# A change to a kernel

A Trainium2 kernel in Tile. Each change is traced through the code before it is run; then its result is given, and at the end why.

## The inputs

From the reference program:

~~~python
D_MODEL = 1024
BATCH = 1
SEQ = 512
DEPTH = 1
D_MIX = D_MODEL
D_PLE = 256
DA = D_MIX // 2
HA = 4
DA_V = DA // HA
DA_QK = DA_V // 2
DB = D_MIX - DA
HB = 16
DB_H = DB // HB
D_IN = 3 * DA + 3 * DB
GRID_W = 64
WIN_R = 8
WIN_C = 16
Q_COLS = 16
K_COLS = 32
ROPE_THETA = 10000.0
EPS = 1e-6
Q_BLOCK = 128
NEG = -1e30
N_GROUPS = 4
EXPERTS_PER_GROUP = 8
N_EXPERTS = N_GROUPS * EXPERTS_PER_GROUP
TOP_K = 2
D_EXPERT = 512
MOE_BLOCK = 128
DEPTH_2 = 2
CTX_LEN = 256
NORM_EPS = 1e-6
N_MIXERS = 2
GQA_HEADS = 16
GQA_KV_HEADS = 4
GQA_GROUP = GQA_HEADS // GQA_KV_HEADS
GQA_HEAD_DIM = 64
GQA_WIDTH = GQA_HEADS * GQA_HEAD_DIM
GQA_KV_WIDTH = GQA_KV_HEADS * GQA_HEAD_DIM
GQA_IN_COLS = 2 * GQA_KV_WIDTH + 2 * GQA_WIDTH
GQA_CTX_COLS = 2 * GQA_KV_WIDTH
MLA_HEADS = 16
MLA_NOPE = 64
MLA_ROPE = 32
MLA_V = 64
MLA_Q_LORA = 384
MLA_KV_LORA = 256
MLA_WIDTH = MLA_HEADS * MLA_V
MLA_CTX_COLS = MLA_KV_LORA + MLA_ROPE
MLA_IN_COLS = MLA_CTX_COLS + MLA_Q_LORA + MLA_WIDTH
def setup_inputs(seed=0):
    out = dict(first_inputs(seed))
    for name, value in second_inputs(seed + 1).items():
        if name != "x":
            out[name + "_2"] = value
    return out
def setup_inputs(seed=0):
    import zlib
    import numpy as np
    out = dict(_drawn_inputs(seed))
    spreads = {}
    factors = {'g_qa': 3.269,
     'g_ka': 3.58,
     'lam_k2': 8.0,
     'g_qb': 8.0,
     'g_kb': 8.0,
     'rpb': 2.919,
     'g_plg': 8.0,
     'g_ple': 6.802,
     'ctx_2': 7.205,
     'c_ctx_2': 2.834,
     'l0_b_mod_2': 8.0,
     'l0_norm_2': 8.0,
     'l0_q_norm_2': 8.0,
     'l0_k_norm_2': 8.0,
     'l1_b_mod_2': 8.0,
     'l1_norm_2': 8.0,
     'l1_kv_a_norm_2': 8.0,
     'l1_q_a_norm_2': 8.0,
     'l1_w_q_b_2': 4.831,
     'l1_q_norm_2': 8.0,
     'l1_k_nope_norm_2': 8.0,
     'l1_k_rope_norm_2': 8.0}
    for name, (base, spread) in spreads.items():
        noise = np.random.default_rng([zlib.crc32(name.encode()), seed]).standard_normal(out[name].shape)
        drawn = base * np.exp(spread * noise) if base else spread * noise
        out[name] = __import__('jax').numpy.asarray(drawn.astype(out[name].dtype))
    for name, factor in factors.items():
        out[name] = (out[name] * factor).astype(out[name].dtype)
    return out
~~~

## The kernel

This version passes the check below. Parts that the changes do not touch are left out, as marked.

~~~python
import math
from contextlib import ExitStack
from itertools import chain
import concourse.bass as bass
import concourse.tile as tile
from concourse import mybir
from concourse.bass import ds
from concourse.masks import make_identity
from concourse._compat import with_exitstack
F32 = mybir.dt.float32
F32R = mybir.dt.float32r
BF16 = mybir.dt.bfloat16
I32 = mybir.dt.int32
U32 = mybir.dt.uint32
AF = mybir.ActivationFunctionType
OP = mybir.AluOpType
AX = mybir.AxisListType
PSUM = bass.MemoryType.PSUM
DRAM = bass.MemoryType.DRAM
P = 128
S = 512
NC4 = S // P
D = 1024
L = 256
E = 32
FE = 512
SLOT = 64
NBLK = 48
EPS = 1e-6
NEG = -1e30
N_X, N_RAW, N_W, N_Y, N_K, N_2 = 8, 4, 11, 14, 6, 12
LAG_D, LAG_N, LAG_C, LAG_G, LAG_M = 2, 2, 1, 2, 2
PREP_LEAD = 2
# ... lines 34 to 40 stand in the diff
        self.t = tiles
    def hi(self, k, c):
        return self.t[c][0][:, k]
    def lo(self, k, c):
        return self.t[c][1][:, k]
class ByFeat:
    def __init__(self, tiles, per):
        self.t, self.per = tiles, per
    def hik(self, k):
        return self.t[k // self.per][:, 0, k % self.per]
    def lok(self, k):
        return self.t[k // self.per][:, 1, k % self.per]
    def hi(self, k, c):
        return self.hik(k)[:, c * P:(c + 1) * P]
    def lo(self, k, c):
        return self.lok(k)[:, c * P:(c + 1) * P]
@with_exitstack
def block_kernel(ctx: ExitStack, tc: tile.TileContext, I, out, dbg=None):
    nc = tc.nc
    dbg = dbg or (lambda name, ap: None)
    cst = ctx.enter_context(tc.tile_pool(name="cst", bufs=1))
    pool = {t: ctx.enter_context(tc.tile_pool(name=t, bufs=n)) for t, n in
            (("px", N_X), ("praw", N_RAW), ("pw", N_W), ("py", N_Y), ("pk", N_K), ("p2", N_2))}
    sm = ctx.enter_context(tc.tile_pool(name="sm", bufs=2))
    dr = ctx.enter_context(tc.tile_pool(name="dr", bufs=1, space=DRAM))
    psS = ctx.enter_context(tc.tile_pool(name="psS", bufs=2, space=PSUM))
    psT = ctx.enter_context(tc.tile_pool(name="psT", bufs=2, space=PSUM))
    psD = ctx.enter_context(tc.tile_pool(name="psD", bufs=2, space=PSUM))
    def allocator(p):
        def f(shape, dt=F32, name=p):
            return pool[p].tile(shape, dt, name=name, tag=p)
        return f
    XT, RAW, W, Y, K3, T2 = (allocator(p) for p in pool)
    def SM(shape, tag, dt=F32, bufs=2):
        return sm.tile(shape, dt, name=tag, tag=tag, bufs=bufs)
    def S2():
        return psS.tile([P, 2, 512], F32, name="s2", tag="s2")
    def T1(dt=F32):
        return psT.tile([P, 512], dt, name="t1", tag="t1")
    def D1(dt=F32):
        return psD.tile([P, 512], dt, name="d1", tag="d1")
    def TP(dt=F32):
        return (D1 if beside[0] else T1)(dt)
    beside = [False]
    def ap_of(src, offset, dims):
        return bass.AP(tensor=src.tensor, offset=src.offset + offset, ap=dims)
    def row_bc(src, n, offset=0):
        return ap_of(src, offset, [[0, P], [1, n]])
    def load(dst, src):
        nc.sync.dma_start(dst, src)
    store = load
    def load_row(t, src, n, offset=0):
        load(t[0:1], ap_of(src, offset, [[n, 1], [1, n]]))
        def spread():
            for o in range(0, n, 512):
                m = min(512, n - o)
                ps = T1()[:, :m]
                mm(ps, ones_row, t[0:1, o:o + m], True, True)
                copy(t[:, o:o + m], ps)
        return spread
    def rows(c):
# ... lines 102 to 107 left out
    held = dict.fromkeys(eng, 0.0)
    def busy(**us):
        for e, t in us.items():
# ... lines 111 to 114 left out
    def share(**us):
        e = min(us, key=lambda e: held[e] + us[e])
        busy(**{e: us[e]})
# ... lines 118 to 120 left out
    def copy(o, i, on=("act", "dve")):
        us = dict(act=0.06 + 0.83 * kcols(o), dve=0.07 + 1.04 * kcols(o))
        e = share(**{n: us[n] for n in on})
# ... lines 124 to 139 left out
        for _ in range(3):
# ... lines 141 to 144 left out
    class Dense:
        def __init__(self, view, nk, ranges, X=None, ntc=NC4, evac=None, ps=None, place=()):
            self.view, self.nk, self.ranges, self.X, self.ntc, self.evac = view, nk, ranges, X, ntc, evac
            self.place, self.fine, self.solo = list(place), 0, None
            self.ncol = sum(n for _, n in ranges)
            self.raw, self.sp, self.ps = [], [], ps or D1
        def load(self, n=None):
            while 2 * len(self.raw) < self.nk and n != 0:
                k0 = 2 * len(self.raw)
                kn = min(2, self.nk - k0)
# ... lines 155 to 159 left out
                self.raw.append(t)
                n = n and n - 1
            return self
        def split(self, n=None):
            while len(self.sp) < len(self.raw) and n != 0:
# ... lines 165 to 172 left out
                else:
                    t = (self.place.pop(0) if self.place else W)(list(src.shape), F32R, name="whi")
# ... lines 175 to 177 left out
                if self.solo or len(self.sp) < self.fine:
                    lo = [(self.solo or K3)([P, self.ncol], F32R, name="wlo") for _ in range(kn)]
                    for k, t in enumerate(lo):
                        e.tensor_tensor(t, src[:, k], hi[k].bitcast(F32), op=OP.subtract)
                else:
                    t = (self.place.pop(0) if self.place else W)(list(src.shape), F32R, name="wlo")
                    e.tensor_tensor(t, src, whole.bitcast(F32), op=OP.subtract)
                    lo = [t[:, k] for k in range(kn)]
                self.sp.append((hi, lo))
                n = n and n - 1
            return self
        def chunk(self, c):
            o = self.ps()[:, :self.ncol]
            X, nk = self.X, self.nk
            for k in range(nk):
# ... lines 193 to 195 left out
                mm(o, X.lo(k, c), hi, False, k == nk - 1)
            self.evac(c, o)
    lo_flip, lo_mod = [0], [1]
    def run_blocks(ds_, done=None, nxt=()):
        for _ in blocks(ds_, done, nxt):
            pass
    def blocks(ds_, done=None, nxt=()):
        q = list(ds_) + list(nxt)
        q[0].load().split()
        for i, d in enumerate(ds_):
            n = q[i + 1] if i + 1 < len(q) else None
            for c in range(d.ntc):
# ... lines 208 to 210 left out
                yield
            if done:
                done(i)
                yield
    def run_groups(make, step=None):
        for _ in group_steps(make):
# ... lines 217 to 227 left out
    def group_steps(make):
# ... lines 229 to 237 left out
        cur = make[0]()
        for f in cur[0]:
            f()
        for i in range(len(make)):
            _, n, st, end, lag = cur
            nxt = make[i + 1]() if i + 1 < len(make) else None
            prep = ahead(nxt[0]) if nxt else []
            per = -(-len(prep) // max(1, n - 1))
            for c in range(n):
                if lag > 1:
                    advance(lag - 1)
                st[0](c)
                def values(st=st, c=c, end=end if c == n - 1 else None):
                    st[2](c)
                    if end:
                        end()
                late.append((lambda st=st, c=c: st[1](c), values))
                if lag == 1:
                    advance(lag)
                for f in prep[:per]:
                    f()
                prep = prep[per:]
                yield
            cur = nxt
        while pos[1] < len(late):
            if pos[0] < len(late):
                late[pos[0]][0]()
                pos[0] += 1
            if pos[0] - pos[1] > 1 or pos[0] == len(late):
                late[pos[1]][1]()
                pos[1] += 1
    def prepared(make, others, first):
        for _ in range(first):
            next(others, None)
        prep, *rest = make()
        for f in ahead(prep):
            f()
            next(others, None)
        return lambda: ([], *rest)
    def ahead(prep):
        runs = []
        for f in prep:
            if f.__name__ == "stage":
                runs.append([[f], []])
            else:
                runs[-1][1].append(f)
        out = []
        for i in range(len(runs) + PREP_LEAD):
            if i < len(runs):
                out += runs[i][0]
            if i >= PREP_LEAD:
                out += runs[i - PREP_LEAD][1]
        return out
    def make_X(y, nk, dst=None):
        hi, lo = dst or (XT([P, nk, P], F32R, name=s) for s in ("Xhi", "Xlo"))
        for k0 in range(0, nk, 4):
            kn = min(4, nk - k0)
            ps = T1()
            for k in range(kn):
                tr(ps[:, k * P:(k + 1) * P], y[:, k0 + k::nk])
            pv = ps[:, :kn * P].rearrange("p (k t) -> p k t", k=kn)
            nc.scalar.copy(hi[:, k0:k0 + kn], pv)
            sub_lo(lo[:, k0:k0 + kn], pv, hi[:, k0:k0 + kn])
        return hi, lo
    def make_Xs(ys, nk):
        per = 1024 // (nk * P)
        X = []
        for c, y in enumerate(ys):
            if c % per == 0:
                t = [Y([P, min(per, len(ys) - c), nk, P], F32R, name=s) for s in ("Xhi", "Xlo")]
            X.append(make_X(y, nk, [u[:, c % per] for u in t]))
        return ByTok(X)
    def row_norm(x, n):
        ssq = SM([P, 1], "ssq1", bufs=4)
        nc.scalar.activation(junk[:, :n], x, AF.Square, accum_out=ssq)
        return rsq(ssq, 1, 1.0 / n)
    def scaled(y, x, r, g):
        nc.vector.scalar_tensor_tensor(y, x, r, g, op0=OP.mult, op1=OP.mult)
    def bcast_h(g, nh):
        return g[:, None, :].to_broadcast([P, nh, g.shape[-1]])
    def rope(y, A, Bt, q):
        nh, d = y.shape[1], y.shape[2]
        t = T2([P, nh, d], name="rope_t")
        Bb = bcast_h(Bt, nh)
        for a in range(0, d, 2 * q):
            nc.gpsimd.tensor_tensor(t[:, :, a:a + q], y[:, :, a + q:a + 2 * q], Bb[:, :, a:a + q], op=OP.mult)
            nc.gpsimd.tensor_tensor(t[:, :, a + q:a + 2 * q], y[:, :, a:a + q], Bb[:, :, a + q:a + 2 * q], op=OP.mult)
        nc.vector.tensor_tensor(y, y, bcast_h(A, nh), op=OP.mult)
        nc.vector.tensor_tensor(y, y, t, op=OP.add)
    def head_norm(dst, nh, d, view, finish, other=None, tag="pssq", gain=None):
        st = {}
        def evac(c, ps):
            if c == 0:
                st["ssq"] = SM([P, NC4, nh], tag + str(nh), bufs=2)
            st["n"] = c + 1
            pv, y = view(ps), dst(c)
            nc.scalar.copy(y, pv)
            if other:
                other(c, ps)
            sq = T2([P, nh, d], name="sq")
            nc.scalar.activation(sq, y, AF.Square)
            nc.vector.tensor_reduce(st["ssq"][:, c], sq, op=OP.add, axis=AX.X)
        def done():
            n = st["n"]
            r = rsq(st["ssq"][:, :n].rearrange("p c h -> p (c h)"), n * nh, 1.0 / d)
            r = r.rearrange("p (c h) -> p c h", c=n)
            for c in range(n):
                y = dst(c)
                o = 0
                if gain is not None:
                    o = gain.shape[-1]
                    for h in range(nh):
                        scaled(y[:, h, :o], y[:, h, :o], r[:, c, h:h + 1], gain)
                if o < d:
                    nc.vector.tensor_tensor(y[:, :, o:], y[:, :, o:],
                                            r[:, c].unsqueeze(2).to_broadcast([P, nh, d - o]), op=OP.mult)
                if finish:
                    finish(c, y)
        return evac, done
    def stack(dst, src, ntc, view=None, high=None):
        for c0 in range(0, ntc, 4):
            cn = min(4, ntc - c0)
            ps = TP(F32R)
            for c in range(cn):
                x = src(c0 + c)
                n = x.shape[1]
                tr(ps[:n, c * P:(c + 1) * P], x)
            ps = ps[:n, :cn * P].bitcast(F32)
            if view:
                copy(*view(dst, ps))
            else:
                copy(dst[:, c0 * P:(c0 + cn) * P], ps)
            if high is not None:
                copy(high[:, c0 * P:(c0 + cn) * P], ps[64:])
# ... lines 372 to 394 left out
    def attn_pair(ntc, nk, prep, scores, v, gate, OT, k_out, lag):
        nkc, n = nk // P, ntc * P
# ... lines 397 to 399 left out
        def A(c):
            pr = []
            st = SM([P, 2], "ast", bufs=6)
            s2 = S2() if nk <= 512 else None
            for h in range(2):
                ps = s2[:, h, :nk] if nk <= 512 else S2().rearrange("p a k -> p (a k)")[:, 1024 - nk:]
                scores(h, c, ps)
                nc.vector.tensor_reduce(st[:, h:h + 1], ps, op=OP.max, axis=AX.X, negate=True)
                p = ((W, RAW)[h] if nk > 512 else T2)([P, nk], name="pr")
                nc.scalar.activation(p, ps, AF.Exp, bias=st[:, h:h + 1],
                                     accum_out=sums[:, c, h:h + 1])
                pr.append(p)
            busy(act=1.7 * nk / 768, dve=1.75 * nk / 768)
            prs[c] = pr
        def turn(c):
            pr = prs.pop(c)
            PT.append([T2([P, 4, P], name="PT") for _ in range(2 * nkc // 4)])
# ... lines 417 to 421 left out
        def values(c):
            if not po:
                po.append(D1())
# ... lines 425 to 429 left out
        def turn_two(c):
            if c % 2 == 0:
                return
            if not PT:
                PT.extend(W([P, 2, n], name="PT") for _ in range(nkc))
# ... lines 435 to 441 left out
        def values_all(c):
            if c < ntc - 1:
                return
            po.append(D1())
# ... lines 446 to 448 left out
        if nk > 512:
# ... lines 450 to 469 left out
    def split_stack(dst, parts, ntc, dup, alloc=None, outs=None):
        alloc = alloc or (T2 if ntc <= 4 else K3)
        d = parts[0].shape[-1]
        r = P // d
        tiles = []
        def stage():
            tiles.append(alloc([P, ntc, r, d], F32R, name="stg"))
# ... lines 477 to 494 left out
        for i, of in ((2, hi), (3, lo))[:t.shape[-2] - 2]:
            e = share(act=0.1 + 0.83 * kcols(x), dve=0.07 + 0.5 * kcols(x))
            (e.copy if e is nc.scalar else e.tensor_copy)(at(i), at(of).bitcast(F32))
    def segments(nk):
        return [(0, nk)] if nk <= 512 else [(0, nk - 512), (nk - 512, 512)]
    def qk_scores(q, k, nk, kr=None):
        def f(h, c, ps):
            for o, n in segments(nk):
                ops = [(q[h][0], b) for b in k[h]]
                if kr is not None:
                    ops.append((q[h][1], kr))
# ... lines 506 to 526 left out
    def mod_steps(cv):
# ... lines 528 to 533 left out
        yield
        for l in range(2):
# ... lines 536 to 540 left out
            for b in range(6):
                ps = D1()
                for j in range(4):
# ... lines 544 to 548 left out
                    if n < 48:
                        ring.append(ask(n))
                nc.vector.tensor_tensor(ms[:, b], ps[:, :P], bm[:, b], op=OP.add)
                if b < 5:
                    yield
# ... lines 554 to 556 left out
            yield
# ... lines 558 to 566 left out
    def gqa_kv(X, ntc, yk, v, fin, ps=None, gain=None):
        evac, done = head_norm(lambda c: yk[:, c], 4, 64, heads4(0, 256, 64), fin,
                               lambda c, ps: copy(v[:, c], ps[:, 256:]), gain=gain)
        return Dense(w0v, 8, [(0, 512)], X, ntc, evac, ps), done
    def gqa_group(X, ntc, hk, yq, sg, fin, ps=None, gain=None):
        evac, done = head_norm(lambda c: yq[:, c], 4, 64, heads4(0, 256, 64), fin,
                               lambda c, ps: twice_silu(sg[:, c], ps[:, 256:], 256), gain=gain)
        return Dense(w0v, 8, [(512 + 256 * hk, 256), (1536 + 256 * hk, 256)], X, ntc, evac, ps), done
    def mla_in(X, ntc, ya, kr, kvg, krg, rk, ps=None):
# ... lines 576 to 581 left out
        def done():
# ... lines 583 to 591 left out
        return Dense(w1v, 8, [(0, 288)], X, ntc, evac, ps), done
    def mla_kv(X, ntc, hg, yk, v, gn, ps=None):
        def other(c, ps):
            copy(v[:, c].rearrange("p (h d) -> p h d", h=4), ps.rearrange("p (h d) -> p h d", h=4)[:, :, 64:])
        evac, done = head_norm(lambda c: yk[:, c], 4, 64, heads4(0, 512, 64),
                               None, other, gain=gn)
        return Dense(kvb_v, 2, [(hg * 512, 512)], X, ntc, evac, ps), done
    def router(lg, res):
# ... lines 600 to 628 left out
        yield
# ... lines 630 to 672 left out
            OG, CG = Y([P, 8, P], F32R, name="og"), SM([P, 8, w], "cg" + name, F32R, bufs=1)
            V.tensor_tensor(CG, i128[:, None, :w].to_broadcast([P, 8, w]), b3(half_, [P, 8, w]), op=OP.is_equal)
            V.tensor_tensor(CG, CG.bitcast(F32), b3(vtok, [P, 8, w]), op=OP.mult)
            V.tensor_tensor(OG, i128[:, None, :].to_broadcast([P, 8, P]), b3(lane, [P, 8, P]), op=OP.is_equal)
            ps = T1()[:, :w]
            for i in range(8):
                mm(ps, OG[:, i], CG[:, i], i == 0, i == 7)
            g = cst.tile([P, w], I32, name=name)
            V.tensor_scalar(g, ps, float(S), None, op0=OP.add)
            return g
        t = new([P, 8, E])
        pos, qv, ovb, col, sl = [new([P, 8]) for _ in range(5)]
        V.tensor_tensor(t, OH, ps[:, 0, :256].rearrange("p (i e) -> p i e", i=8), op=OP.mult)
        V.tensor_reduce(pos, t, op=OP.add, axis=AX.X)
        V.tensor_scalar(qv, pos, float(SLOT), 1024.0, op0=OP.is_ge, op1=OP.mult)
        V.tensor_tensor(sl, pos, ep64, op=OP.add)
        V.tensor_tensor(sl, sl, qv, op=OP.add)
        res.append(table("gidx", ehf, sl, G))
        yield
        inc, exc, nblk = new([P, E]), new([P, E]), new([P, E])
        ni = new([P, E], I32)
        V.tensor_scalar(ni, ps[:, 1, :E], float(SLOT - 1), None, op0=OP.add)
        V.tensor_scalar(ni, ni, 6, None, op0=OP.logical_shift_right)
        V.tensor_scalar(nblk, ni, 1.0, -1.0, op0=OP.max, op1=OP.add)
        V.tensor_tensor_scan(inc, one_row, nblk, 0.0, OP.mult, OP.add)
        V.tensor_tensor(exc, inc, nblk, op=OP.subtract)
        novf = cst.tile([P, 1], I32, name="novf")
        V.tensor_scalar(novf, inc[:, E - 1:E], 1.0, None, op0=OP.add)
        V.tensor_scalar(novf, novf, 1, None, op0=OP.logical_shift_right)
        V.tensor_tensor(t, OH, exc[:, None, :].to_broadcast([P, 8, E]), op=OP.mult)
        V.tensor_reduce(ovb, t, op=OP.add, axis=AX.X)
        V.tensor_copy(ei, pos)
        V.tensor_scalar(ei, ei, 6, None, op0=OP.logical_shift_right)
        V.tensor_copy(qv, ei)
        V.scalar_tensor_tensor(sl, qv, -float(SLOT), pos, op0=OP.mult, op1=OP.add)
        V.tensor_tensor(ovb, ovb, qv, op=OP.add)
        V.scalar_tensor_tensor(ovb, ovb, E - 1.0, exf, op0=OP.add, op1=OP.subtract)
        V.tensor_scalar(qv, qv, 0.0, None, op0=OP.is_gt)
        V.tensor_tensor(ovb, ovb, qv, op=OP.mult)
        V.tensor_tensor(col, exf, ovb, op=OP.add)
        yidx = cst.tile([P, 8], I32, name="yidx")
        V.scalar_tensor_tensor(yidx, col, float(SLOT), sl, op0=OP.mult, op1=OP.add)
        halves(col, ehf, ep64)
        V.tensor_tensor(sl, sl, ep64, op=OP.add)
        V.tensor_scalar(ehf, ehf, -float(G), None, op0=OP.add)
        oidx = table("oidx", ehf, sl, NBLK // 2 - G)
        a, oe = new([P, 16, E]), new([P, 16])
        V.tensor_tensor(a, inc[:, None, :].to_broadcast([P, 16, E]), b3(i128[:, :16], [P, 16, E]), op=OP.is_le)
        V.tensor_reduce(oe, a, op=OP.add, axis=AX.X)
        ovf_e = cst.tile([P, 16], I32, name="ovf_e")
        V.tensor_scalar(ovf_e, oe, E - 1.0, None, op0=OP.min)
        V.tensor_tensor(gs, gl, b3(gm, [P, NC4, 4]), op=OP.subtract)
        nc.scalar.activation(ge, gs, AF.Exp)
        V.tensor_reduce(gsum, ge, op=OP.add, axis=AX.X)
        V.reciprocal(gate, gsum)
        wts = cst.tile([P, 2, NC4], F32, name="wts")
        e2, rd = new([P, NC4]), new([P, NC4])
        V.tensor_tensor(e2, m8[:, :, 1], m8[:, :, 0], op=OP.subtract)
        nc.scalar.activation(e2, e2, AF.Exp)
        V.tensor_scalar(rd, e2, 1.0, None, op0=OP.add)
        V.reciprocal(rd, rd)
# ... lines 734 to 740 stand in the diff
        X = ByTok([ada_X(cx[c], A, Bs) for c in range(2)])
        g0 = SM([P, 256], "g0", bufs=1)
        load(g0, row_bc(I["R2"], 256))
        qg, kg = g0[:, 0:64], g0[:, 128:192]
        nc.vector.tensor_scalar(qg, qg, 0.125, None, op0=OP.mult)
        yk = T2([P, 2, 4, 64], name="cyk")
# ... lines 747 to 754 stand in the diff
            yield
            for c in range(2):
                d.chunk(c)
            if done:
                done()
            yield
        blk, done = gqa_kv(X, 2, yk, vc, None, ps, kg)
        yield from block(blk, done)
        store(kv0_d[0].rearrange("(c p) n -> p c n", p=P), yk.rearrange("p c h d -> p c (h d)"))
        store(kv0_d[1].rearrange("(c p) n -> p c n", p=P), vc)
        OT = ByFeat([XT([P, 2, 2, L], F32R, name="cot") for _ in range(4)], 2)
        for hk in range(4):
            yq = T2([P, 2, 4, 64], name="cyq")
            sg = T2([P, 2, 256], name="csg")
            blk, done = gqa_group(X, 2, hk, yq, sg, None, ps, qg)
            yield from block(blk, done)
            kS = []
            def pair(pr):
                qS = [[], []]
                prep = split_stack(kS, [yk[:, :, hk]], 2, "k") if pr == 0 else []
                for h in range(2):
                    prep += split_stack(qS[h], [yq[:, :, 2 * pr + h]], 2, "q")
                return attn_pair(2, L, prep, qk_scores(qS, [kS, kS], L), lambda kc, h: vc[:, kc, hk * 64:(hk + 1) * 64],
                                 lambda: sg[:, :, pr * P:(pr + 1) * P].rearrange("p c (h d) -> p c h d", h=2),
                                 OT, 2 * hk + pr, LAG_C)
            yield from group_steps([lambda pr=pr: pair(pr) for pr in range(2)])
        G = mod_row(0, 1, 2)
        wov = I["l0_w_out_2"].rearrange("(c p) n -> p c n", p=P)
        for b in range(2):
            cols = slice(b * 512, (b + 1) * 512)
            def evac(c, ps):
                t = T2([P, 512], name="cy")
                nc.vector.tensor_tensor(t, ps, G[:, cols], op=OP.mult)
                nc.gpsimd.tensor_tensor(cx[c][:, cols], cx[c][:, cols], t, op=OP.add)
            yield from block(Dense(wov, 8, [(b * 512, 512)], OT, 2, evac, ps))
        for c in range(2):
            dbg(f"ctx1_{c}", cx[c])
        A, Bs = mod_row(1, 1, 1), mod_row(1, 1, 0)
        X = ByTok([ada_X(cx[c], A, Bs) for c in range(2)])
        ya = [T2([P, 256], name="cya") for _ in range(2)]
        g1 = Y([P, 896], name="g1")
        load_row(g1, I["R3"], 896)()
        blk, done = mla_in(X, 2, ya, krc, g1[:, 256:512], g1[:, 0:32], None, ps)
# ... lines 798 to 807 stand in the diff
    krc = cst.tile([P, 2, 32], F32, name="krc")
    w_in_v = I["w_in"].rearrange("(p c) n -> p c n", c=8)
    xs = []
    gmix = None
    blk = [Dense(w_in_v, 8, [(b * 512, 512)]) for b in range(6)]
    for c in range(NC4):
        x = Y([P, D], name="xc")
        load(x, I["x"][rows(c), :])
        xs.append(x)
        if c == 0:
            gmix = Y([P, D], name="gmix")
            load(gmix, row_bc(I["g_mix"], D))
            blk[0].load(2)
        if c == 1:
            blk[0].load()
    R1 = Y([P, 576], name="R1")
    load(R1, row_bc(I["R1"], 576))
    tabd = Y([P, 2, NC4, 64], name="tabd")
    load(tabd, I["tab_d"])
    Xt = []
    for c in range(NC4):
        r = row_norm(xs[c], D)
        scaled(xs[c], xs[c], r, gmix)
        Xt.append(make_X(xs[c], 8))
        blk[0].split(1)
    X = ByTok(Xt)
    for d in blk:
        d.X = X
    rq = rope_rows("dq", R1, 0, tabd, 64, 0.125)
    rk = rope_rows("dk", R1, 128, tabd, 64)
    lams = SM([P, 4], "lams", bufs=1)
    lamj = T2([P, 2, 64], name="lamj")
    lam4 = R1[:, 256:512].rearrange("p (a d) -> p a d", a=4)
    nc.vector.tensor_tensor(lamj, lam4[:, 0::2], lam4[:, 1::2], op=OP.mult)
    nc.vector.tensor_reduce(lams[:, 0:2], lamj, op=OP.add, axis=AX.X)
    nc.scalar.activation(lams[:, 0:2], lams[:, 0:2], AF.Exp)
    neglam = cst.tile([P, 1], F32, name="neglam")
    nc.vector.tensor_tensor(lams[:, 2:3], lams[:, 1:2], lams[:, 0:1], op=OP.subtract)
    nc.vector.tensor_scalar(neglam, lams[:, 2:3], -0.2, None, op0=OP.add)
    gsub = cst.tile([P, 1], F32, name="gsub")
    load(gsub, ap_of(I["g_sub"], 0, [[1, P], [1, 1]]))
    nc.vector.tensor_scalar(gsub, gsub, 0.8, None, op0=OP.mult)
    gqk = cst.tile([P, 32], F32, name="gqk")
    nc.vector.scalar_tensor_tensor(gqk, R1[:, 512:544], 32.0 ** -0.5, R1[:, 544:576], op0=OP.mult, op1=OP.mult)
    def two(name):
        t = [Y([P, 2, 512], name=name) for _ in range(2)]
        def f(c):
            return t[c // 2][:, c % 2]
        f.t = t
        return f
    def vh(ps, h):
        return ps.rearrange("p (h d) -> p h d", h=h)
    def vh2(t, h):
        return t.rearrange("p c (h d) -> p c h d", h=h)
    yqa, yka, va = two("yqa"), two("yka"), two("va")
    dones = []
    for i, (y, rt) in enumerate(((yqa, rq), (yka, rk))):
        def fin(c, y_, rt=rt):
            rope(y_, rt[:, 0, c], rt[:, 1, c], 32)
        ev, dn = head_norm(lambda c, y=y: vh(y(c), 8), 8, 64, lambda ps: vh(ps, 8), fin)
        blk[i].evac = ev
        dones.append(dn)
    blk[2].evac = lambda c, ps: copy(va(c), ps)
    dones.append(lambda: None)
    run_blocks(blk[:3], lambda i: dones[i](), blk[3:4])
# ... lines 873 to 886 left out
    def diff_head(h):
        st = [[], []]
        prep = []
        qt = W([P, 2, 512], F32R, name="dq")
        for m in range(2):
            kt = W([P, 2, 512], F32R, name="dk")
            for y, kind, o in ((yqa, "q", [qt[:, m]]), (yka, "k", [kt[:, 0], kt[:, 1]])):
                prep += split_stack(st[m], [vh2(t, 8)[:, :, 2 * h + m] for t in y.t], NC4, kind,
                                    K3 if kind == "k" else None, o)
        r1 = SM([P, NC4], "dr1", bufs=3)
        po, pms = [], {}
        def A(c):
# ... lines 899 to 905 left out
            pm = W([P, 2, 512], name="pm")
# ... lines 907 to 923 left out
        def values(c):
            if not po:
                po.append(D1())
# ... lines 927 to 964 left out
    blk[3].evac, blk[4].evac, blk[5].evac = ev3, ev4, vb_evac
    second = blocks(blk[3:], lambda i: (dn3, dn4, lambda: None)[i]())
    heads = [lambda h=h: diff_head(h) for h in range(4)]
    heads[0] = prepared(heads[0], second, D_PRE)
    for _ in second:
# ... lines 970 to 978 left out
    def nbr_group(g):
# ... lines 980 to 983 left out
        def stage_of(y, u, to, dup):
            def stage():
                t = K3([P, 2, 4, 3, 32], F32R, name="nstg")
                split_rows(t, y.t[u].rearrange("p c (h d) -> p c h d", h=16)[:, :, hs], dup)
                to.append(t.rearrange("p c h a d -> p c h (a d)"))
            return stage
        def turn_of(i, to, dst, box, dup):
            def turn():
                if i % 2 == 0:
                    box.append(W([P, 2, 512], F32R, name="n" + dup))
                s = box[-1][:96, i % 2]
                dst[i].append(s)
# ... lines 996 to 1008 left out
        def A(j):
# ... lines 1010 to 1020 left out
            sc = W([P, 4, 256], name="nsb")
# ... lines 1022 to 1033 left out
        def turn(j):
# ... lines 1035 to 1037 left out
            pT = W([P, 2, 4, P], name="npT")
# ... lines 1039 to 1064 left out
    next(fill)
    w_out_v = I["w_out"].rearrange("(c p) n -> p c n", p=P)
    b_out = [Dense(w_out_v, 8, [(b * 512, 512)], OT, place=() if b else [Y] * 6) for b in range(2)]
# ... lines 1068 to 1071 left out
    def matrix(v, place=None, after=None):
        rows_ = []
        for alloc, n in place or ([(W, 2)] * 4 if v.shape[1] == 8 else [(Y, 1)] * 4):
# ... lines 1075 to 1080 left out
    def early_weights():
        early[0] = [matrix(w13[0][0], [(K3, 1)] * 6 + [(T2, 1)] * 2), matrix(w13[1][0], [(T2, 1)] * 4 + [(W, 2)] * 2)]
    def mod_step():
        units[0] += 1
        if units[0] >= MOD_FROM and (units[0] - MOD_FROM) % 2 == 0:
            next(fill, None)
# ... lines 1087 to 1092 left out
    for _ in fill:
# ... lines 1094 to 1106 left out
    for c in range(NC4):
        hx.append(Y([P, D], name="hx"))
# ... lines 1109 to 1113 left out
    def wo_evac(b):
        cols = slice(b * 512, (b + 1) * 512)
        def f(c, ps):
# ... lines 1117 to 1134 left out
            xn_c.append(xn[:, 0:1])
# ... lines 1136 to 1139 left out
    early[0].append(matrix(w2v[0]))
    run_blocks(b_out)
    next(rout)
    next(rout)
    gidx, = res
    lo_mod[0] = 4
    cx = [Y([P, D], name="cx") for _ in range(2)]
    def passing(v, ring):
        last = [None, None]
        def f(k):
            if last[0] != k:
                ring.append(ring.pop(0))
# ... lines 1152 to 1155 left out
    def expert(w, xT, dst, own=None):
# ... lines 1157 to 1165 left out
        nc.vector.scalar_tensor_tensor(th[:, 256:], th[:, :256], 1.0, ps[:, :256], op0=OP.add, op1=OP.mult)
        nc.vector.scalar_tensor_tensor(th[:, :256], th[:, 256:], 0.5, ps[:, 256:], op0=OP.mult, op1=OP.mult)
        yield
        pT = T1()
        for c in range(4):
            tr(pT[:64, rows(c)], th[:, c:256:4])
        pTv = pT[:64].rearrange("p (c g s) -> p c g s", c=4, g=2)
        nc.scalar.copy(hT[:64], pTv[:, :, 0])
        nc.vector.tensor_copy(hT[64:], pTv[:, :, 1])
        py = D1()
        for c in range(4):
            for g in range(2):
                mm(py[g * 64:(g + 1) * 64], hT[:, c], w2t(c)[:, g * 512:(g + 1) * 512], c == 0, c == 3)
        copy(y, py)
        for g in range(2):
            store(dst[:, g * 512:(g + 1) * 512], y[g * 64:(g + 1) * 64])
        yield
    def rows_T(x):
        xT = Y([P, 8, P], name="exT")
        for k0 in (0, 4):
            ps = T1()
            for k in range(4):
                tr(ps[:, rows(k)], x[:, k0 + k::8])
            copy(xT[:, k0:k0 + 4], ps.rearrange("p (k s) -> p k s", k=4))
        return xT
    xg = [Y([P, D], name="xg") for _ in range(2)]
    for x in xg:
        nc.vector.memset(x, 0.0)
    def gather(x, src, idx):
        nc.gpsimd.indirect_dma_start(out=x, out_offset=None, in_=src,
                                     in_offset=bass.IndirectOffsetOnAxis(ap=idx, axis=0),
                                     bounds_check=src.shape[0] - 1, oob_is_err=False)
    def overflow():
        n_over = nc.values_load(novf[0:1, 0:1], min_val=0, max_val=8)
        with tc.For_i(0, n_over, 1) as iv:
            r13, r2 = [T2([P, 512], name="wp") for _ in range(3)], [Y([P, D], name="wp") for _ in range(2)]
            ix = SM([P, 1], "oix", I32)
            nc.vector.tensor_copy(ix, oidx[:, ds(iv, 1)])
            xo = Y([P, D], name="xo")
            nc.vector.memset(xo, 0.0)
            gather(xo, xn_d, ix)
            xTo = rows_T(xo)
            own = [T2([P, 512], name="eo") for _ in range(2)]
            for j in range(2):
                ev = nc.sync.value_load(ovf_e[0:1, ds(2 * iv + j, 1)], min_val=0, max_val=E - 1)
                w = [passing(a[ds(ev, 1)].rearrange("o p c n -> p (o c) n"), r)
                     for a, r in zip((*w13, w2v), (r13, r13, r2))]
                dst = y_d[ds(2 * iv + (E + j), 1)].rearrange("o s n -> (o s) n")
                for _ in expert(w, lambda k, j=j: xTo[:, k, j * SLOT:(j + 1) * SLOT], dst, own):
                    pass
    xp, gp = [], []
    def ple_load():
        if not xp:
            gp.append(Y([P, D], name="gple"))
            gp.append(load_row(gp[0], I["g_ple"], D))
            for c in range(NC4):
                x = T2([P, 256], name="px")
                load(x, I["p"][rows(c), :])
                xp.append(x)
    def ple():
        wpv = I["w_ple"].rearrange("(p c) n -> p c n", c=2)
        blks = [Dense(wpv, 2, [(b * 512, 512)]).load().split() for b in range(2)]
        ple_load()
        gp[1]()
        Xp = make_Xs(xp, 2)
        yield
        for b, d in enumerate(blks):
# ... lines 1233 to 1239 stand in the diff
                nc.scalar.activation(junk[:, :512], us[c][b], AF.Square, accum_out=ssq[:, b:b + 1])
            nc.vector.tensor_tensor(ssq[:, 0:1], ssq[:, 0:1], ssq[:, 1:2], op=OP.add)
            r = rsq(ssq[:, 0:1], 1, 1.0 / D)
            nc.vector.tensor_scalar(r, r, 0.5, None, op0=OP.mult)
            for b in range(2):
                scaled(us[c][b], us[c][b], r, gp[0][:, b * 512:(b + 1) * 512])
            yield
# ... lines 1247 to 1253 stand in the diff
          2: [matrix(w, [(XT, 2)] * 4, xn_c[3]) for w in (w13[0][2], w13[1][2])]}
    def weights(e):
        w = ws.setdefault(e, [])
        for i, v in enumerate((*w13, w2v)):
            if len(w) <= i:
                w.append(matrix(v[e]))
        return w
    ws[3] = [matrix(w13[i][3], None, gidx[:, 0:1]) for i in range(2)]
    w_plg_v = I["w_plg"].rearrange("(p c) n -> p c n", c=8)
    b_plg = [Dense(w_plg_v, 8, [(b * 512, 512)]) for b in range(2)]
    gather(xg[0], xn_d, gidx[:, 0:1])
    for _ in rout:
        pass
    _, wts, yidx, oidx, ovf_e, novf = res
    dbg("wts", wts)
    for e in range(PREL):
        weights(e)
    for e in range(E):
        if e == OVF_AT:
            overflow()
        w = weights(e)
        if e % 2 == 0:
            x = xg[(e // 2) % 2]
            if e:
                gather(x, xn_d, gidx[:, e // 2:e // 2 + 1])
            xT = rows_T(x)
        if e == E - 1:
            gplg = Y([P, D], name="gplg")
            gplg_done = load_row(gplg, I["g_plg"], D)
            h2 = [Y([P, D], name="h2") for _ in range(NC4)]
            for c in range(NC4):
                load(h2[c], h_d[rows(c), :])
        if e == PLE_AT:
            ple_load()
        cur = expert(w, lambda k, xT=xT, e=e: xT[:, k, (e % 2) * 64:(e % 2) * 64 + 64], y_d[e])
        next(cur)
        for _ in last or ():
            pass
        last = cur
        while due(e) > 0:
            paid[0] += 1
            next(filler, None)
    for _ in last:
        pass
    while len(us) < PLE_FIRST:
        next(filler)
    Xt = []
# ... lines 1301 to 1316 stand in the diff
        r = row_norm(h, D)
# ... lines 1318 to 1323 stand in the diff
    X = ByTok(Xt)
    A, Bs = mod_row(0, 0, 1), mod_row(0, 0, 0)
    Xt = []
    def plg_evac(b):
        cols = slice(b * 512, (b + 1) * 512)
        def f(c, ps):
            th = T2([P, 512], name="pth")
            nc.scalar.activation(th, ps, AF.Tanh, scale=0.5)
            nc.vector.scalar_tensor_tensor(th, th, 1.0, us[c][b], op0=OP.add, op1=OP.mult)
            nc.vector.tensor_tensor(h2[c][:, cols], h2[c][:, cols], th, op=OP.add)
            if b:
                dbg(f"h3_{c}", h2[c])
                store(h3_d[rows(c), :], h2[c])
                Xt.append(ada_X(h2[c], A, Bs))
        return f
    wkv = Dense(w0v, 8, [(0, 512)])
    for b, d in enumerate(b_plg):
        d.X, d.evac = X, plg_evac(b)
    lo_mod[0] = 1
    run_blocks(b_plg, None, [wkv])
    X = ByTok(Xt)
    R2 = SM([P, 256], "R2", bufs=1)
    load(R2, row_bc(I["R2"], 256))
    taba = Y([P, 2, NC4, 64], name="taba")
    load(taba, I["tab_a"])
    rq = rope_rows("dq", R2, 0, taba, 64, 0.125)
    rk = rope_rows("dk", R2, 128, taba, 64)
    yk = Y([P, NC4, 4, 64], name="gyk")
    vx = Y([P, NC4, 256], name="gvx")
    ykc = T2([P, 2, 4, 64], name="gykc")
    vc = T2([P, 2, 256], name="gvc")
    load(ykc.rearrange("p c h d -> p c (h d)"), kv0_d[0].rearrange("(c p) n -> p c n", p=P))
    load(vc, kv0_d[1].rearrange("(c p) n -> p c n", p=P))
    def rope_fin(rt, q):
        return lambda c, y: rope(y, rt[:, 0, c], rt[:, 1, c], q)
    pieces = [gqa_kv(X, NC4, yk, vx, rope_fin(rk, 16))]
    qg = []
    for hk in range(4):
        yq = Y([P, NC4, 4, 64], name="gyq")
        sg = Y([P, NC4, 256], name="gsg")
        qg.append((yq, sg))
        pieces.append(gqa_group(X, NC4, hk, yq, sg, rope_fin(rq, 16)))
    wkv.X, wkv.evac = X, pieces[0][0].evac
    qkv = blocks([wkv] + [d for d, _ in pieces[1:]], lambda i: pieces[i][1]())
    def v_of(vc, vx, hd):
        return lambda kc: (vc[:, kc] if kc < 2 else vx[:, kc - 2])[:, hd * 64:(hd + 1) * 64]
    OT = ByFeat([XT([P, 2, 1, 512], F32R, name="ot") for _ in range(8)], 1)
    wov = I["l0_w_out_2"].rearrange("(c p) n -> p c n", p=P)
    kS = {}
    def gqa_pair(hk, pr):
        yq, sg = qg[hk]
        qS = [[], []]
        prep = []
        if pr == 0:
            kS[hk] = []
            prep += split_stack(kS[hk], [ykc[:, :, hk], yk[:, :, hk]], 6, "k")
        for h in range(2):
            prep += split_stack(qS[h], [yq[:, :, 2 * pr + h]], NC4, "q")
        vf = v_of(vc, vx, hk)
        return attn_pair(NC4, 768, prep, qk_scores(qS, [kS[hk]] * 2, 768), lambda kc, h: vf(kc),
                         lambda: sg[:, :, pr * P:(pr + 1) * P].rearrange("p c (h d) -> p c h d", h=2), OT, 2 * hk + pr,
                         LAG_G)
    beside[0] = True
    b_out = [Dense(wov, 8, [(b * 512, 512)], OT, place=() if b else [Y] * 8) for b in range(2)]
# ... lines 1388 to 1390 left out
    def gqa_step():
        next(qkv, None)
# ... lines 1393 to 1395 left out
    def residual(l, src, bs, fin, nxt=()):
        G = mod_row(l, 0, 2)
        hx = []
        for c in range(NC4):
            hx.append(Y([P, D], name="hx"))
# ... lines 1401 to 1414 left out
    def fin0(c, x, cols, b):
        if b:
            dbg(f"x1_{c}", x)
            store(x1_d[rows(c), :], x)
            Xt.append(ada_X(x, A, Bs))
    win = Dense(w1v, 8, [(0, 288)])
    residual(0, h3_d, b_out, fin0, [win])
    X = ByTok(Xt)
# ... lines 1423 to 1448 left out
    b_g = [Dense(w1v, 8, [(672 + b * 512, 512)], X, NC4, g_evac(b), place=() if b else [Y] * 4) for b in range(2)]
# ... lines 1450 to 1453 left out
    def mla_group(hg):
        yk = Y([P, NC4, 4, 64], name="myk")
        vx = Y([P, NC4, 256], name="mvx")
        yq = [Y([P, 2, 4, 96], name="yq") for _ in range(2)]
        blk, done = mla_kv(None, NC4, hg, yk, vx, kgn, dense_ps)
# ... lines 1459 to 1462 left out
        def kv_done():
            done()
            for i, t in ((0, yk.rearrange("p c h d -> p c (h d)")), (1, vx)):
                store(kvc_d[i][L:].rearrange("(c p) n -> p c n", p=P)[:, :, hg * 256:(hg + 1) * 256], t)
        def q_done():
            dn()
            for i, t in enumerate(yq):
                store(q_d[i * 2 * P:(i + 1) * 2 * P].rearrange("(c p) n -> p c n", p=P)[:, :, hg * 384:(hg + 1) * 384],
                      t.rearrange("p c h d -> p c (h d)"))
        return [(blk, kv_done), (Dense(qb_v, 3, [(hg * 384, 384)], None, NC4, ev, dense_ps), q_done)]
    def in_done():
        d_in()
        lat["kv"] = make_Xs(ya, 2)
    def qa_done():
# ... lines 1477 to 1479 left out
        lat["q"] = make_Xs(yqa, 3)
# ... lines 1481 to 1487 left out
    grp = [mla_group(hg) for hg in range(4)]
    todo = list(chain(*grp))
    for d, _ in todo:
        d.solo = T2
    def merged():
        for i, _ in enumerate(blocks([win, b_qa], lambda i: (in_done, qa_done)[i](), [todo[0][0]])):
            if i == MLA_FIRST:
                b_g[0].load().split()
            yield
# ... lines 1497 to 1499 left out
        for _ in groups:
            n += 1
            yield
            if n >= MLA_MIX[0] and (n - MLA_MIX[0]) % MLA_MIX[1] == 0:
                next(gates, None)
                yield
        yield from gates
    b_1 = merged()
    def mla_pair(ko):
# ... lines 1509 to 1512 left out
        def stage():
# ... lines 1514 to 1516 left out
            sg.append(t)
        prep = [stage]
        kT = [(K3 if i < 2 or ko % 2 == 0 else XT if ko < 7 else Y)([P, 768], F32R, name="kS") for i in range(4)]
        for h in range(2):
            prep += split_stack(kS[h], [k[:, :, h]], 6, "k", (K3 if ko == 0 else XT if ko < 4 else Y),
# ... lines 1522 to 1527 left out
    b_out = [Dense(wov1, 8, [(b * 512, 512)], OT, place=() if b else [Y] * 8) for b in range(2)]
    late = split_late(b_out[0], 32)
    def mla_step():
        for _ in range(MLA_ST):
            next(b_1, None)
# ... lines 1533 to 1599 left out
def kernel(**inputs):
    import concourse.bacc as _bacc
    from concourse.bass_utils import run_bass_kernel_spmd as _run
    nc = _bacc.Bacc("TRN2", target_bir_lowering=False, num_devices=1)
    arrays = layouts(inputs)
    I = {n: nc.dram_tensor("in_" + n, a.shape, mybir.dt.from_np(a.dtype), kind="ExternalInput").ap()
         for n, a in arrays.items()}
# ... lines 1607 to 1611 left out
~~~

## The check

Each version is built for the chip and then run in the instruction-level simulator with its race detector on. The run must end, and the outputs must be finite and agree with the reference within bounds. A version can fail by a data race, a semaphore race, a deadlock, NaN or inf, wrong values, a read of memory that it has not written, or a refusal by the build. The simulator fills memory that was never written with NaN and refuses most reads of bytes that still belong to an earlier tile. Tile gives a tile its slot at its first write; tiles of one tag take their slots in the order in which the code first writes them, while other ready work may be reordered; a deadlock over slots is found when the kernel is built.

## Change 1, to the kernel above

~~~diff
--- before.py
+++ after.py
@@ -34,7 +34,7 @@
 D_PRE, GQA_PRE, MLA_PRE = 5, 14, 34
 MOD_FROM, EARLY = 2, 30
 CTX_FROM, CTX_RATE, CTX_FINE = 2, 1.65, 3
-PREL, OVF_AT, PLE_AT, PLE_FIRST = 2, 24, 29, 2
+PREL, OVF_AT, PLE_AT, PLE_FIRST = 2, 24, 29, 4
 MLA_ST, MLA_FIRST, MLA_MIX = 2, 8, (1, 3)
 class ByTok:
     def __init__(self, tiles):
@@ -734,7 +734,7 @@
         V.tensor_tensor(wts[:, 0], gate, rd, op=OP.mult)
         V.tensor_tensor(wts[:, 1], wts[:, 0], e2, op=OP.mult)
         res.extend((wts, yidx, oidx, ovf_e, novf))
-    def ctx_path(cx):
+    def ctx_path(cx, ple):
         for c in range(2):
             load(cx[c], I["ctx_2"][rows(c), :])
         A, Bs = mod_row(0, 1, 1), mod_row(0, 1, 0)
@@ -747,8 +747,8 @@
         vc = T2([P, 2, 256], name="cvc")
         def ps():
             return S2()[:, 0]
-        def block(d, done=None):
-            d.fine = CTX_FINE
+        def block(d, done=None, fine=CTX_FINE):
+            d.fine = fine
             d.load()
             yield
             d.split()
@@ -798,10 +798,12 @@
         yield from block(blk, done)
         X2 = make_Xs(ya, 2)
         for hg in range(4):
+            if hg == 2:
+                yield from ple()
             yk = T2([P, 2, 4, 64], name="cyk")
             vc = T2([P, 2, 256], name="cvc")
             blk, done = mla_kv(X2, 2, hg, yk, vc, g1[:, 192:256], ps)
-            yield from block(blk, done)
+            yield from block(blk, done, CTX_FINE if hg < 2 else 0)
             for i, t in ((0, yk.rearrange("p c h d -> p c (h d)")), (1, vc)):
                 store(kvc_d[i][:L].rearrange("(c p) n -> p c n", p=P)[:, :, hg * 256:(hg + 1) * 256], t)
             yield
@@ -1233,7 +1235,11 @@
             d.X = Xp
             d.evac = lambda c, ps, b=b: copy(us[c][b], ps)
         for c in range(NC4):
-            us.append([(K3 if c < 3 else T2)([P, 512], name="pu") for _ in range(2)])
+            if c < 3:
+                us.append([K3([P, 512], name="pu") for _ in range(2)])
+            else:
+                pu = Y([P, D], name="pu")
+                us.append([pu[:, b * 512:(b + 1) * 512] for b in range(2)])
             ssq = SM([P, 2], "ussq")
             for b in range(2):
                 blks[b].chunk(c)
@@ -1247,7 +1253,7 @@
     def due(e):
         return int(CTX_RATE * max(0, e + 1 - CTX_FROM)) - paid[0]
     us, paid = [], [0]
-    filler = chain(ctx_path(cx), ple())
+    filler = ctx_path(cx, ple)
     last = None
     ws = {0: early[0],
           1: [matrix(w13[0][1], [(RAW, 2)] * 4), matrix(w13[1][1])],
@@ -1301,16 +1307,15 @@
     yks = []
     def fetch(c):
         for k in range(2):
-            yk = Y([P, D], name="yk")
+            yk = W([P, D], name="yk")
             i = k * NC4 + c
             gather(yk, y_d.rearrange("b s n -> (b s) n"), yidx[:, i:i + 1])
             yks.append(yk)
-    fetch(0)
+    for c in range(NC4):
+        fetch(c)
     gplg_done()
     for c in range(NC4):
         h = h2[c]
-        if c + 1 < NC4:
-            fetch(c + 1)
         for k in range(2):
             nc.vector.scalar_tensor_tensor(h, yks[2 * c + k], wts[:, k, c:c + 1], h, op0=OP.mult, op1=OP.add)
         dbg(f"h2_{c}", h)
@@ -1318,6 +1323,7 @@
         x = Y([P, D], name="xp")
         scaled(x, h, r, gplg)
         Xt.append(make_X(x, 8))
+        next(filler, None)
         next(filler, None)
     for _ in filler:
         pass
~~~

### Trace

1. The hunks in order:
   - `PLE_FIRST` goes from 2 to 4.
   - `ctx_path` takes `ple`, and `block` takes `fine`.
   - `yield from ple()` runs inside the context path before `hg == 2`. For `hg` 2 and 3 `fine` is 0, so tag pk gives way to pw.
   - The `pu` tiles for c = 3 move from two T2 tiles to one Y tile, sliced in halves.
   - `filler` is now `ctx_path(cx, ple)` alone.
   - The `yk` gather tiles move from Y to W, all eight are fetched up front, and there are two `next(filler, None)` per chunk.

2. Names. `ple` is defined before `filler` is built. `us` is assigned before the generator first runs, and `gp` and `xp` exist. `pu[:, b*512:(b+1)*512]` is a [P,512] float32 SBUF slice of a [P,1024] tile, written by `copy`, squared by ACT and scaled by DVE. Both halves are written before they are read. This closes on `d.evac = lambda c, ps, b=b: copy(us[c][b], ps)`.

3. pk has 6 slots. The `pu` tiles for c = 0..2 take all 6 and live until `plg_evac`. Could `hg` 2 or 3 ask for pk meanwhile? The lo branch tests `self.solo or len(self.sp) < self.fine`; `fine` is 0 and `solo` is None, so lo goes to `W`. `split_stack` with K3 is not used in that part of the context path. The hi branch's condition is left out; its else arm prints `W` as well. No pk demand is printed.

4. pw has 11 slots. The eight `yk` tiles are first written before any is read. `for _ in last` has already issued the last expert's reads of its weights. `PLE_FIRST` = 4 forces `len(us) == 4`, and `us.append` for c = 3 is followed by both chunks before the next yield, so the four pw tiles of `ple` are already read. One `hg` block in flight adds whi and wlo: 8 + 2 = 10. The next block's pair follows the reads of `yks[0]` and `yks[1]` in code order. This fits in 11.

5. Gathers: `yidx` comes from `res` and `y_d` from the expert stores. All experts' stores precede `fetch(0)` in code, and Tile tracks the DRAM tile. Fetching earlier within the same tail adds no unordered access.

6. When does `ple` first run? The yields of `ctx_path` are counted. A block yields after load, after split and after its chunks: 3.
   - `gqa_kv`: 3.
   - Each `hk`: block 3 plus two pairs of two chunks, 4, so 7; four of them make 28, total 31. (The chunk count that `attn_pair` returns is in left-out lines; its argument `ntc` is 2.)
   - Two output blocks: 6, total 37.
   - `mla_in`: 3, total 40.
   - `hg` 0 and 1: 3 + 1 each, total 48.

   So the 49th `next(filler)` resumes after yield 48 and enters `ple`.

7. How many steps do the experts pay? `due(30)` counts to int(1.65 * 29) = int(47.85) = 47. `due(31)` counts to int(1.65 * 30) = int(49.5) = 49. At e = 31 steps 48 and 49 are taken, and step 49 runs `ple` up to its first yield: load and split of both blocks, `gp[1]()`, and `Xp = make_Xs(xp, 2)`. In the version before, step 49 was still in the `hg` part of the context path (56 steps in all), so `ple` began only after `for _ in last`.

8. Which py tiles are live at that step? `N_Y` is 14.
   - `w2` of expert 31: `matrix(v[e])` with `v.shape[1]` of 4 takes `[(Y, 1)] * 4`. That is 4, all unread, because only the first `next(cur)` has run; the `w2t(c)` matmuls come after its yield.
   - `gplg`: 1, read only at the tail.
   - `h2`: 4, loaded at e = 31.
   - `gple`: 1, loaded at e = 29 by `ple_load` and read later by `scaled`.
   - `g1`: 1, needed for `g1[:, 192:256]` at `hg` 2 and 3.
   - `X2`: `per` = 1024 // 256 = 4, so one Xhi and one Xlo, 2, needed by `hg` 2 and 3.

   The sum is 4 + 1 + 4 + 1 + 1 + 2 = 13. The shared `xT` was last read by the first stage of expert 31, so it is free. Both `xg` tiles had their last transposes at e = 28 and e = 30. `w2` of expert 30 was read by `for _ in last or ()` before the filler loop.

9. What does `make_Xs(xp, 2)` ask for? `per` is 4 and there are four inputs, so one pair: `t = [Y(...) for s in ("Xhi", "Xlo")]`, 2 tiles. 13 + 2 = 15 against 14. Xhi gets the last slot and Xlo waits.

10. Can a release come from elsewhere? `gplg`, `h2` and `gple` are still to be read by code after this point. `g1` and `X2` are released by `hg` 3, which follows all of `ple` and needs its `pu` work first. Only `w2` of expert 31 can go early, through the expert's remaining stages.

11. Can those stages pass the waiting one? In `make_X`, each of the four inputs takes `ps = T1()`. psT has 2 slots. Input 0 holds one until `sub_lo(lo, pv, hi)` has read it, and that write targets Xlo, which has no slot. Input 1 takes the second slot in the same way. Expert 31's next stage begins with `pT = T1()`, the same tag, first written later in code. It needs one of those PSUM slots, so its `hT`, and with it the `w2t(c)` matmuls, cannot run.

12. The circle is: Xlo waits for a py slot from `w2[31]`; `w2[31]` waits for the matmuls; these wait for `pT`; `pT` waits for the t1 slots; those wait for the write into Xlo. Reordering of ready work does not help, since first writes within tag t1 keep code order.

13. Could the earlier passing count contradict this? At the h2 loads the old code has these 13 plus `xT`, 14 exactly, and asks for no further py tile before expert 31 finishes. The count is consistent with 14 slots.

14. Weighing: names, pk, pw and gather order close. The py demand at step 49 leads to a cycle over slots on every schedule, found at build. The forecast is a deadlock. The remaining doubt is the chunk count in left-out `attn_pair` lines, since one more yield would keep `ple` out of the expert loop.

Verdict before the run: it deadlocks (chance of passing: 24 in 100).

### Result

The version deadlocked.

~~~text
DeadlockException: Deadlock detected!
Tile raw_9504 (needed by I-9505, InstDMACopy from kernel.py::90) is waiting for a slot of tag 'praw' of pool 'praw' (bufs=4); all of that tag's slots are held by raw_9301, raw_9413, raw_9500, raw_9502.
Tile t1_9086 (needed by I-9087, InstMatmult from kernel.py::106) is waiting for a slot of tag 't1' (without tag= or offset=, a tile's tag is its name) of pool 'psT' (bufs=2); all of that tag's slots are held by t1_9076, t1_9081.
Tile Xlo_9075 (needed by I-9080, InstTensorTensor from kernel.py::126) is waiting for a slot of tag 'py' of pool 'py' (bufs=14); all of that tag's slots are held by Xhi_8467, Xhi_9074, Xlo_8468, g1_8239, gple_8741, gplg_8987, h2_8989, h2_8990, h2_8991, h2_8992, we_8979, we_8981, we_8983, we_8985.
If the tiles on a line above must be live at the same time, raise bufs= for their tag or give some of them another tag.
  line 1614, in kernel: with tile.TileContext(nc, schedule_with_timeline_sim=True) as tc:
~~~

## Trying a fix

Steps 7 to 12 found it: `Xlo_9075` lacks a `py` slot, beside `Xhi_9074` and four unread `we` tiles, while `t1_9076` and `t1_9081` block `t1_9087`. One repair holds `ple` until expert 31's stages are issued; a flag does so without relying on yield counts.

~~~diff
--- before.py
+++ after.py
@@ -800,4 +800,6 @@
         for hg in range(4):
             if hg == 2:
+                while not experts_done[0]:
+                    yield
                 yield from ple()
             yk = T2([P, 2, 4, 64], name="cyk")
@@ -1253,5 +1255,5 @@
     def due(e):
         return int(CTX_RATE * max(0, e + 1 - CTX_FROM)) - paid[0]
-    us, paid = [], [0]
+    us, paid, experts_done = [], [0], [False]
     filler = ctx_path(cx, ple)
     last = None
@@ -1302,4 +1304,5 @@
     for _ in last:
         pass
+    experts_done[0] = True
     while len(us) < PLE_FIRST:
         next(filler)
~~~

After `for _ in last`, the four `we` tiles have their reads issued. Nine older `py` tiles plus the `ple` pair and `pu` make 12 of 14; the tail's `x` tiles come after the pair's reads. Eight `yk` and one `hg` pair make 10 of 11 in `pw`. The flag is set before any loop that drains the filler, so none spins. The remaining risk is demand in left-out lines or a second slot cycle in the tail, which seems modest. Chance of passing: 85 in 100.

The patched version passed the check.

The pass confirms that holding `ple` until `experts_done[0]` is set removes the circle; the patched version was not run on a chip. The patch cures the fault. By the count of step 6 filler step 49 now only yields. `ple` still runs before `hg == 2`. Taking the `Xp` pair from another tag is another place to mend.

## Why change 1 failed

The deciding rule, from the message and the check's text, is that tiles of one tag take slots in the order in which the code first writes them, and a slot stays held while reads of its tile are still ahead. Before the change, `ple` followed the whole context path and so began after `for _ in last`, when the readers of expert 31's `w2` stood ahead of its tile requests in code.

On a chip. The build stops while the instructions are being ordered, so no program exists and nothing reaches a chip.

The trace in hindsight. Steps 8 to 12 decided it, and they hold. The one PSUM tile that waits in the message is `t1_9086`; `I-9087` is the instruction that needs it, and the text before the patch is wrong to name a tile `t1_9087`. It comes five numbers after `t1_9081`, as that one does after `t1_9076`, so it is likely the tile of the third `make_X` input, which stands ahead of the `pT` that the trace named.

Step 13's count is loose. At the `h2` loads, in code order, the `w2` of expert 30 is still unread too, because `for _ in last or ()` stands after them, so the demand is 18 and not 14. The older code passes because the tiles over 14 can wait for expert 30's remaining stages. This does not touch the forecast.

Step 6 assumed the chunk count in left-out `attn_pair` lines. The failure inside `make_Xs` beside live `we` tiles shows that `ple` was entered in the expert loop, though not at which step. The patched version waits on a flag and does not rest on that count. Step 3 left a hi-branch condition unseen, and the patched version shows no pk trouble under this check.

To carry over. When a generator that allocates tiles is moved earlier into a paced filler, count the steps to find which loop trip now reaches it, then list every live tile of each tag it asks for at that point. Check too whether the work that would free a slot must queue behind it for PSUM tiles of a shared tag.
